# A change to a kernel

A Trainium2 kernel in Tile. Each change is traced through the code before it is run; then its result is given, and at the end why.

## The inputs

From the reference program:

~~~python
D_MODEL = 1024
BATCH = 1
SEQ = 256
DEPTH = 1
DEC_BATCH = 1
DEC_SEQ = 1024
PAST_LEN = 128
SSD_WIDTH = D_MODEL
SSD_HEADDIM = 64
SSD_HEADS = SSD_WIDTH // SSD_HEADDIM
SSD_GROUPS = 2
SSD_HPG = SSD_HEADS // SSD_GROUPS
SSD_STATE = 128
SSD_CHUNK = 128
CONV_K = 5
CONV_CH = SSD_WIDTH + 2 * SSD_GROUPS * SSD_STATE
GLA_HEADS = 4
GLA_KEY = D_MODEL // 2
GLA_VAL = D_MODEL
GLA_DK = GLA_KEY // GLA_HEADS
GLA_DV = GLA_VAL // GLA_HEADS
GLA_LOWRANK = 16
GLA_GATE_NORM = 16.0
GLA_CHUNK = 64
MIX_WIDTH = SSD_WIDTH + GLA_VAL
IN_SIZES = (SSD_WIDTH, SSD_WIDTH, SSD_GROUPS * SSD_STATE, SSD_GROUPS * SSD_STATE, SSD_HEADS, SSD_HEADS,
            GLA_KEY, GLA_KEY, GLA_VAL, GLA_VAL, GLA_LOWRANK)
IN_PROJ = sum(IN_SIZES)
MEM_TOKENS = 256
MEM_HEADS = 4
MEM_HD = D_MODEL // MEM_HEADS
D_FF = 4 * D_MODEL
ALPHA = (2 * DEPTH) ** 0.25
BETA = (8 * DEPTH) ** -0.25
LN_EPS = 1e-5
RMS_EPS = 1e-5
kernel_name = "hybrid_ssd_gla_memory_encoder"
_first_inputs = setup_inputs
~~~

The reference program's inputs, by name, type and shape:

~~~text
x_prompt: float32 [1, 256, 1024]
x_sample: float32 [1, 1024, 1024]
mem_prompt: float32 [1, 256, 1024]
mem_sample: float32 [1, 256, 1024]
w_in: float32 [1, 1024, 5680]
conv_w: float32 [1, 5, 1536]
conv_b: float32 [1, 1536]
a_log_f: float32 [1, 16]
a_log_b: float32 [1, 16]
dt_bias_f: float32 [1, 16]
dt_bias_b: float32 [1, 16]
d_skip: float32 [1, 16]
ssd_norm_g: float32 [1, 1024]
w_gk_f: float32 [1, 16, 512]
b_gk_f: float32 [1, 512]
w_gk_b: float32 [1, 16, 512]
b_gk_b: float32 [1, 512]
gla_norm_g: float32 [1, 256]
w_out: float32 [1, 2048, 1024]
ln1_g: float32 [1, 1024]
ln1_b: float32 [1, 1024]
w_mq: float32 [1, 1024, 1024]
w_mk: float32 [1, 1024, 1024]
w_mv: float32 [1, 1024, 1024]
w_mo: float32 [1, 1024, 1024]
ln2_g: float32 [1, 1024]
ln2_b: float32 [1, 1024]
w_ff1: float32 [1, 1024, 4096]
w_ff2: float32 [1, 4096, 1024]
ln3_g: float32 [1, 1024]
ln3_b: float32 [1, 1024]
~~~

## The kernel

This version passes the check below. Parts that the changes do not touch are left out, as marked.

~~~python
from contextlib import ExitStack
import concourse.bass as bass
import concourse.tile as tile
from concourse import mybir
from concourse._compat import with_exitstack
from concourse.masks import make_identity
F32 = mybir.dt.float32
F32R = mybir.dt.float32r
BF16 = mybir.dt.bfloat16
U8 = mybir.dt.uint8
AF = mybir.ActivationFunctionType
ALU = mybir.AluOpType
PSUM = bass.MemoryType.PSUM
DRAM = bass.MemoryType.DRAM
P = 128
NT = 10
TOK = NT * P
SEQS = ((0, 2), (2, 10))
FIRST = {0, 2}
LAST = {1, 9}
D = 1024
KD = D // P
ALPHA = 2.0 ** 0.25
EPS = 1e-5
WIDTHS = ((0, 256), (256, 512), (768, 512))
NIO = 8
ATANH = [1.0 / (2 * i + 1) for i in range(1, 9)]
@with_exitstack
def encoder_layer(ctx: ExitStack, tc: tile.TileContext, A, out, hook=None):
    nc = tc.nc
    PE, DVE, ACT, POOL, SP = nc.tensor, nc.vector, nc.scalar, nc.gpsimd, nc.sync
    dram = ctx.enter_context(tc.tile_pool(name="dram", bufs=1, space=DRAM))
    cst = ctx.enter_context(tc.tile_pool(name="cst", bufs=1))
    ring = ctx.enter_context(tc.tile_pool(name="ring", bufs=1))
    psum = ctx.enter_context(tc.tile_pool(name="psum", bufs=8, space=PSUM))
    ctx.enter_context(tc.manual_schedule(engines={mybir.EngineType.PE}))
    S = {}
    def scratch(name, shape):
        S[name] = dram.tile(shape, F32, name=name)
        return S[name]
# ... lines 41 to 59 left out
    d_x2 = scratch("d_x2", [NT, P, D])
    d_h = scratch("d_h", [16, P, 7, 640])
    ident = cst.tile([P, P], F32, name="ident")
    make_identity(nc, ident)
    nhalf = cst.tile([P, 1], F32, name="nhalf")
    DVE.memset(nhalf, -0.5)
    def pst(name="ps"):
        return psum.tile([P, 512], F32, tag="ps", name=name)
    def f32(ap):
        return ap.bitcast(F32)
    def pool_of(e, name, bufs=1, side=None):
        return e.enter_context(tc.tile_pool(name=name, bufs=bufs, reuse_waits="tile", side=side))
    gmix = cst.tile([P, 16], F32, name="gmix")
    def load_raw(src):
        raw = ring.tile([P, D], F32, tag="raw", name="raw", bufs=2)
        SP.dma_start(raw, src)
        return raw
    spare = []
    early_raw = []
    def wsplit(src, gain, in_spare, eng=DVE):
        raw = early_raw.pop(0) if early_raw else load_raw(src)
        w = (spare[0] if in_spare else ring).tile([P, 2, D], F32R, tag="w", name="w", bufs=spare[1] if in_spare else 6)
        if gain is None:
            ACT.activation(w[:, 0], raw, AF.Copy)
            eng.tensor_tensor(w[:, 1], raw, f32(w[:, 0]), op=ALU.subtract)
        else:
            ACT.activation(w[:, 0], raw, AF.Copy, scale=gain)
            DVE.scalar_tensor_tensor(out=w[:, 1], in0=raw, scalar=gain, in1=f32(w[:, 0]),
                                     op0=ALU.mult, op1=ALU.subtract)
        return w
# ... lines 90 to 100 left out
    def ahead(n):
        while len(ready) < min(used[0] + n, len(specs)):
            sp = specs[len(ready)]
            if sp[2] and not spare:
                return
            ready.append(wsplit(*sp))
    def weights(n, more=2):
        ahead(n + more)
        used[0] += n
        return ready[used[0] - n:used[0]]
    def ch_major(w, xh, xl, spans):
        return ch_majors([w], xh, xl, spans)[0]
    def ch_majors(ws, xh, xl, spans):
        pss = [[pst() for _ in spans] for _ in ws]
        for k in range(KD):
            for w, ps in zip(ws, pss):
                wv = w.rearrange("p s (k c) -> p s k c", k=KD)
                for i, (s, xx) in enumerate(((0, xh), (0, xl), (1, xh))):
                    for t, (o, n) in zip(ps, spans):
                        PE.matmul(t[:, :n], wv[:, s, k, :], xx[k][:, o:o + n],
                                  start=(k == 0 and i == 0), stop=(k == KD - 1 and i == 2))
        return pss
    def tok_major(ws, xh, xl, t):
        return tok_majors(ws, xh, xl, [t])[0]
    def tok_majors(ws, xh, xl, ts):
        pss = [pst() for _ in ts]
        for k in range(KD):
            wv = ws[k // 2].rearrange("p s (k c) -> p s k c", k=2)
            for t, ps in zip(ts, pss):
                sl = slice(t * P, (t + 1) * P)
                for i, (xx, s) in enumerate(((xh, 0), (xh, 1), (xl, 0))):
                    PE.matmul(ps, xx[k][:, sl], wv[:, s, k % 2, :],
                              start=(k == 0 and i == 0), stop=(k == KD - 1 and i == 2))
        return pss
    def transpose_split(src, th, tl, t):
        for h in range(2):
            ps = pst()
            for j in range(4):
                k = 4 * h + j
                PE.transpose(ps[:, j * P:(j + 1) * P], src[:, k * P:(k + 1) * P], ident)
            hv = th[:, 4 * h:4 * h + 4, t * P:(t + 1) * P]
            lv = tl[:, 4 * h:4 * h + 4, t * P:(t + 1) * P]
            pv = ps.rearrange("p (k c) -> p k c", k=4)
            ACT.activation(hv, pv, AF.Copy)
            DVE.tensor_tensor(lv, pv, f32(hv), op=ALU.subtract)
    def layer_norm(pool, r, gb, o):
        st = pool.tile([P, 2, 6], F32, tag="lnst", name="lnst")
        for h in range(2):
            DVE.bn_stats(st[:, h, :], r[:, h * 512:(h + 1) * 512])
        mv = pool.tile([P, 2], F32, tag="lnmv", name="lnmv")
        DVE.bn_aggr(mv, st)
        rs = pool.tile([P, 1], F32, tag="lnrs", name="lnrs")
        POOL.tensor_scalar_add(rs, mv[:, 1:2], EPS)
        POOL.tensor_tensor(rs, rs, nhalf, op=ALU.pow)
        DVE.scalar_tensor_tensor(out=r, in0=r, scalar=mv[:, 0:1], in1=gb[:, 0], op0=ALU.subtract, op1=ALU.mult)
        DVE.scalar_tensor_tensor(out=o, in0=r, scalar=rs, in1=gb[:, 1], op0=ALU.mult, op1=ALU.add)
    def rms_scale(pool, ss, n, width, eps):
        POOL.tensor_scalar(ss, ss, 1.0 / width, eps, op0=ALU.mult, op1=ALU.add)
        POOL.tensor_tensor(ss, ss, nhalf.to_broadcast([P, n]), op=ALU.pow)
    def parted(pool, src, tag, bufs, eng=None):
        t = pool.tile([P, 2, src.shape[-1]], F32R, tag=tag, name=tag, bufs=bufs)
        ACT.activation(t[:, 0], src, AF.Copy)
        (eng or DVE).tensor_tensor(t[:, 1], src, f32(t[:, 0]), op=ALU.subtract)
        return t
    def mm3(ps, a, b, start=True, stop=True):
        for i, (p, q) in enumerate(((0, 0), (0, 1), (1, 0))):
            PE.matmul(ps, a[:, p], b[:, q], start=start and i == 0, stop=stop and i == 2)
    esc = ExitStack()
    sc = pool_of(esc, "sc", side="right")
    tokT = {n: sc.tile([P, NT, 2, 16], F32, name=n) for n in ("dtT", "acsT", "wdT", "eaT", "aclT")}
    dec = sc.tile([P, 2, 16, NT], F32, name="dec")
    gmid = sc.tile([P, 2, 4, NT], F32, name="gmid")
    gend = sc.tile([P, 2, 4, NT], F32, name="gend")
    grat = sc.tile([P, 2, 4, NT], F32, name="grat")
    dskip = sc.tile([P, 16], F32, name="dskip")
    e1 = ExitStack()
    p1 = pool_of(e1, "p1")
    xh = p1.tile([P, KD, TOK], F32R, name="xh")
    xl = p1.tile([P, KD, TOK], F32R, name="xl")
# ... lines 180 to 183 left out
    def t5(name, dt=F32):
        return w5.tile([P, 1284], dt, tag="t5", name=name, bufs=11)
    reset = w5.tile([P, TOK + 1], BF16, name="reset")
    DVE.memset(reset, 1.0)
    DVE.memset(reset[:, 0:TOK + 1:P], 0.0)
    small = w5.tile([P, 2 + 12 * 6], F32, name="small")
# ... lines 190 to 192 left out
    wgk = w5.tile([96, 2, 4, P], F32R, name="wgk")
    lrT = w5.tile([96, TOK], F32R, name="lrT")
# ... lines 195 to 198 left out
        raw = t5("xraw")
# ... lines 200 to 211 left out
    ps, first = ch_majors(weights(2), xhk, xlk, WIDTHS)
# ... lines 213 to 225 left out
    H = slice(64, 128)
    for d in range(2):
        SP.dma_start(d_u[d], u[64 + 32 * d:80 + 32 * d, :TOK])
    Q = TOK // 4
# ... lines 230 to 239 left out
        DVE.tensor_scalar(r, e, 2.0, None, op0=ALU.add)
        DVE.reciprocal(r, r)
        DVE.tensor_tensor(s, e, r, op=ALU.mult)
        DVE.tensor_tensor(r, s, s, op=ALU.mult)
# ... lines 244 to 246 left out
        DVE.scalar_tensor_tensor(out=p, in0=p, scalar=1.0, in1=s, op0=ALU.add, op1=ALU.mult)
        DVE.tensor_scalar(uq, uq, 0.0, None, op0=ALU.max)
        DVE.scalar_tensor_tensor(out=p, in0=p, scalar=2.0, in1=uq, op0=ALU.mult, op1=ALU.add)
# ... lines 250 to 252 left out
    def dt_path():
        e_, r_, s_ = (t5(n) for n in ("dte", "dtr", "dts"))
        e, r, p = (t[H, :TOK] for t in (e_, r_, p_))
        nega = w5.tile([P, 1], F32, name="nega")
        ACT.activation(nega, alog, AF.Exp)
        DVE.tensor_scalar(nega, nega, -1.0, None, op0=ALU.mult)
        DVE.tensor_scalar(e, p, nega[H], None, op0=ALU.mult)
# ... lines 260 to 266 left out
        for d, (lo, at) in enumerate(((64, P - 1), (96, 0))):
# ... lines 268 to 272 left out
        DVE.tensor_tensor(r, r, p, op=ALU.mult)
# ... lines 274 to 324 left out
    def defer(n, f):
        later.append([n, f])
    def run_later():
        todo = []
        for e in later[:]:
            e[0] -= 1
            if e[0] == 0:
                later.remove(e)
                todo.append(e[1])
        for f in todo:
            f()
# ... lines 336 to 348 left out
    def ratios():
        for d in range(2):
            for s0, s1 in SEQS:
                if d == 0:
                    a, b = slice(s0 + 1, s1), slice(s0, s1 - 1)
                else:
                    a, b = slice(s0, s1 - 1), slice(s0 + 1, s1)
                o = grat[:, d, :, b]
                POOL.tensor_tensor(o, gend[:, d, :, b], gmid[:, d, :, b], op=ALU.subtract)
                POOL.tensor_tensor(o, o, gmid[:, d, :, a], op=ALU.add)
                ACT.activation(o, o, AF.Exp, scale=1.0 / 16.0)
    defer(3, ratios)
    NV = 4
    ws = weights(4)
    for t in range(NV):
        ps = tok_major(ws, xhk, xlk, t)
# ... lines 365 to 369 left out
    ub = [w5.tile([P, 1288], F32, name=f"ub{i}") for i in range(2)]
    for t in ub:
        POOL.memset(t, 0.0)
    OFF = {0: 2, 256: 262, 768: 774}
    def conv(b, t):
        acc = t5("cacc")
# ... lines 376 to 381 left out
        for o, (lo, n) in ((0, (0, 256)), (256, (260, 1024))):
            DVE.scalar_tensor_tensor(out=acc[:, o:o + n], in0=s[:, lo:lo + n], scalar=1.0, in1=acc[:, lo:lo + n],
                                     op0=ALU.add, op1=ALU.mult)
        sv = acc[:, :TOK].rearrange("p (c l) -> p c l", c=NT)
        if b >= 8:
            SP.dma_start(d_bc[:, :, b - 8, :].rearrange("c p l -> p c l"), sv)
        if b < 10:
            defer(3 if b < 2 else 2, lambda: conv_transposed(b, sv))
    def conv_transposed(b, sv):
        xt = t5("cxt")
        for c0, cn in ((0, 4), (4, 4), (8, 2)):
            ps = pst()
            for i in range(cn):
                PE.transpose(ps[:, i * P:(i + 1) * P], sv[:, c0 + i, :], ident)
            ACT.activation(xt[:, c0 * P:(c0 + cn) * P], ps[:, :cn * P], AF.Copy)
        dst = d_x[:, :, b * P:(b + 1) * P] if b < 8 else d_bt[:, :, b - 8, :]
        ACT.dma_start(dst.rearrange("c p l -> p c l"), xt[:, :TOK].rearrange("p (c l) -> p c l", c=NT))
    for b in range(12):
        ps = ch_major(weights(1)[0], xhk, xlk, WIDTHS)
# ... lines 401 to 407 left out
    ws = weights(4)
# ... lines 409 to 414 left out
    dfac = io.tile([P, NT, 16], F32, name="dfac")
    def load_io(src, name):
        t = io.tile([P, D], F32, tag="io", name=name, bufs=NIO)
        if src is not None:
            SP.dma_start(t, src)
        return t
    def ssd_load(c):
        b = {"x": load_io(d_x[c], "x")}
        b["cc"] = io.tile([P, 2, P], F32, tag="cc", name="cc", bufs=2)
        SP.dma_start(b["cc"], d_bc[c, :, 2:4])
        if c not in LAST:
            b["hb"] = load_io(d_hb[c], "hb")
            b["bt"] = io.tile([P, 2, P], F32, tag="bt", name="bt", bufs=2)
            SP.dma_start(b["bt"], d_bt[c])
        b["mt"] = [load_io(d_m[c][:, 8 * g:8 * g + 8], "mt") for g in range(2)]
        b["z"] = load_io(d_z[c], "z")
        return b
    eb = ExitStack()
    pb = pool_of(eb, "pb", 2)
    def ssd_xw(pool, c, d, xt):
        xw = (io.tile([P, D], F32, tag="io", name="xw", bufs=NIO) if pool is None else
              pool.tile([P, D], F32, tag="xw", name="xw", bufs=1)).rearrange("p (h e) -> p h e", h=16)
        POOL.tensor_tensor(xw, xt.rearrange("p (h e) -> p h e", h=16),
                           tokT["wdT"][:, c, d, :, None].to_broadcast([P, 16, 64]), op=ALU.mult)
        return xw.rearrange("p h e -> p (h e)")
    def ssd_state(pool, tag, bufs, c, d, h, xw, bt, parts=None):
        hn = pool.tile([P, D], F32, tag=tag, name="hs", bufs=bufs)
# ... lines 442 to 456 left out
    def gla_kT(pool, kk):
        ps = pst()
        for h in range(4):
            PE.transpose(ps[:, h * P:(h + 1) * P], kk[:, h, :], ident)
        return parted(pool, ps, "kT", 1)
    def gla_state(pool, tag, bufs, c, d, g, kT, v, inplace=False):
        gn = g if inplace and g is not None else pool.tile([P, D], F32, tag=tag, name="gs", bufs=bufs)
# ... lines 464 to 478 left out
    def back_load(c):
        xt = load_io(d_x[c], "bx")
        bt = pb.tile([P, 2, P], F32, tag="bb", name="bb")
        SP.dma_start(bt, d_bt[c])
        v = load_io(d_v[c], "bv")
        kk = pb.tile([P, 4, P], F32, tag="bk", name="bk")
        SP.dma_start(kk, d_qk[c, :, 3])
        return xt, bt, v, kk
# ... lines 487 to 506 left out
    mlow = pb.tile([P, P], F32, name="mlow", bufs=1)
    SP.dma_start(mlow, A["mlow"])
    low = pb.tile([P, P], U8, name="low", bufs=1)
    DVE.tensor_tensor(low, mlow, ident, op=ALU.subtract)
    def prepare():
        def load(c, g):
            rows = []
            for d in range(2):
                t = pb.tile([P, 8, P], F32, tag=f"row{d}", name=f"row{d}", bufs=2 - d)
                SP.dma_start(t, d_acs[c, d, 8 * g:8 * g + 8][None].to_broadcast([P, 8, P]))
                rows.append(t)
            return rows
        todo = [(c, g) for c in range(NT) for g in range(2)]
        nxt = load(0, 0)
        for i, (c, g) in enumerate(todo):
            if g == 0:
                bc = pb.tile([P, 4, P], F32, tag="bc", name="bc", bufs=1)
                SP.dma_start(bc, d_bc[c])
                yield
                cb = pb.tile([P, 2, P], F32, tag="cb", name="cb")
                cd = pb.tile([P, 2], F32, tag="cd", name="cd")
# ... lines 528 to 567 left out
    def ssd_diag(c, b, y, tmp):
        ss = io.tile([P, 2], F32, tag="ss", name="ss", bufs=2)
# ... lines 570 to 584 left out
    def early(name, n):
        return pb.tile([P, 8, P], F32, tag="row1", name=name, bufs=1).rearrange("p h l -> p (h l)")[:, :512]
    prep, back = prepare(), backward()
    cnt = 0
    EARLY = 50
    for cb in range(6):
# ... lines 591 to 594 left out
        for t in range(0 if cb else NV, NT):
# ... lines 596 to 601 left out
            ev = pb.tile([P, 512], F32, tag="ev", name="ev")
# ... lines 603 to 626 left out
    es = ExitStack()
    spare[:] = pool_of(es, "spare"), 3
    def project(mT, ws):
        ps = [pst(), pst()]
        for k in range(KD):
            for i, (a, s) in enumerate(((0, 0), (0, 1), (1, 0))):
                for j in range(2):
                    PE.matmul(ps[j], mT[:, a, k, :], ws[k][:, s, j * 512:(j + 1) * 512],
                              start=(k == 0 and i == 0), stop=(k == KD - 1 and i == 2))
        return ps
# ... lines 637 to 640 left out
    def turn(mix):
        mT = mx.tile([P, 2, KD, P], F32R, tag="mT", name="mT", bufs=1)
        transpose_split(mix, mT[:, 0], mT[:, 1], 0)
        return mT
    def ssd_out(c, mT):
        xr = mx.tile([P, D], F32, tag="acc", name="xr")
        SP.dma_start(xr, A["x"][c])
        ps = project(mT, wo)
        for j in range(2):
            sl = slice(j * 512, (j + 1) * 512)
            DVE.scalar_tensor_tensor(out=xr[:, sl], in0=xr[:, sl], scalar=ALPHA, in1=ps[j],
                                     op0=ALU.mult, op1=ALU.add)
        SP.dma_start(d_acc[c], xr)
    def late(name, n):
        return q2.tile([P, 512], F32, tag=name, name=name, bufs=n)
# ... lines 656 to 658 left out
    for c in range(NT):
        b, nxt = nxt, ssd_load(c + 1) if c + 1 < NT else None
        xw = xw_next if not c else ssd_xw(q2, c, 0, b["x"]) if c not in LAST else None
        if c:
            y = mx.tile([P, D], F32, tag="y", name="y", bufs=3)
# ... lines 664 to 681 left out
    gb1 = q3.tile([P, 2, D], F32, name="gb1", bufs=1)
    SP.dma_start(gb1, A["ln"][0][None].to_broadcast([P, 2, D]))
    mlow = q3.tile([P, P], F32, name="mlow3", bufs=1)
    SP.dma_start(mlow, A["mlow"])
    low = q3.tile([P, P], U8, name="low", bufs=1)
    DVE.tensor_tensor(low, mlow, ident, op=ALU.subtract)
    dmul = q3.tile([P, P], F32, name="dmul", bufs=1)
    SP.dma_start(dmul, A["dmul"])
    def gla_load(c):
        b = {"qk": [load_io(d_qk[c][:, 2 * d:2 * d + 2], "qk").rearrange("p (a h l) -> p a h l", a=2, h=4)
                    for d in range(2)],
             "v": load_io(d_v[c], "v")}
        if c not in LAST:
            b["gb"] = load_io(d_gb[c], "gb")
        return b
    def gla_att(b):
        att = q3.tile([P, 4, P], F32, tag="att", name="att", bufs=1)
        pa = [pst(), pst()]
        for d in range(2):
            for h in range(4):
                PE.matmul(pa[d][:, h * P:(h + 1) * P], b["qk"][d][:, 1, h, :], b["qk"][d][:, 0, h, :],
                          start=True, stop=True)
        DVE.tensor_tensor(att, pa[0].rearrange("p (h l) -> p h l", h=4), dmul[:, None, :].to_broadcast([P, 4, P]),
                          op=ALU.mult)
        DVE.copy_predicated(att, low[:, None, :].to_broadcast([P, 4, P]), pa[1].rearrange("p (h l) -> p h l", h=4))
        return parted(q3, att.rearrange("p h l -> p (h l)"), "attp", 1)
    def gla_o(b, att, gf):
        o = mx.tile([P, D], F32, tag="y", name="o", bufs=3)
        ss = q3.tile([P, 4], F32, tag="gss", name="gss")
        for hh in range(2):
# ... lines 712 to 721 left out
            for j in range(2):
                h = 2 * hh + j
                sq = q3.tile([P, 256], F32, tag="gsq", name="gsq", bufs=1)
# ... lines 725 to 732 left out
    def gla_out(c, mT):
        acc = mx.tile([P, D], F32, tag="acc", name="acc")
        SP.dma_start(acc, d_acc[c])
        ps = project(mT, wo)
        for j in range(2):
            sl = slice(j * 512, (j + 1) * 512)
            DVE.tensor_tensor(acc[:, sl], ps[j], acc[:, sl], op=ALU.add)
        layer_norm(q3, acc, gb1, acc)
        SP.dma_start(d_x1[c], acc)
# ... lines 742 to 744 left out
    for c in range(NT):
        b, nxt = nxt, gla_load(c + 1) if c + 1 < NT else None
        b["g"] = q3.tile([P, D], F32, tag="g", name="g", bufs=1)
# ... lines 748 to 770 left out
    ahead(1)
    esc.close()
    epm = ExitStack()
    pm = pool_of(epm, "pm", side="right")
    mh = pm.tile([P, KD, 512], F32R, name="mh")
    ml = pm.tile([P, KD, 512], F32R, name="ml")
    mhk = [mh[:, k, :] for k in range(KD)]
    mlk = [ml[:, k, :] for k in range(KD)]
    for j in range(4):
        hv, lv = (m[:, 2 * j:2 * j + 2, :].rearrange("p k l -> p (k l)") for m in (mh, ml))
        raw = pm.tile([P, D], F32, tag="xt", name="mraw", bufs=2)
        SP.dma_start(raw, A["memT"][j])
        ACT.activation(hv, raw, AF.Copy)
        DVE.tensor_tensor(lv, raw, f32(hv), op=ALU.subtract)
    mT = turn(prev)
    w_mk = weights(1, 0)
    x1_raw = {}
    def x1_load(t):
        x1_raw[t] = pm.tile([P, D], F32, tag="xt", name="xt", bufs=2)
        SP.dma_start(x1_raw[t], d_x1[t])
# ... lines 791 to 793 left out
    gla_out(NT - 1, mT)
    e3.close()
    emx.close()
    es.close()
    es = ExitStack()
    spare[:] = pool_of(es, "spare"), 2
    ek = ExitStack()
    pk = pool_of(ek, "pk")
    KT = pk.tile([P, 2, KD, 256], F32R, tag="KT", name="KT")
    V = pk.tile([P, 2, D], F32, tag="V", name="V")
    e4 = ExitStack()
    p4 = pool_of(e4, "p4")
    xh = p4.tile([P, KD, TOK], F32R, name="x1h")
    xl = p4.tile([P, KD, TOK], F32R, name="x1l")
    xhk = [xh[:, k, :] for k in range(KD)]
    xlk = [xl[:, k, :] for k in range(KD)]
    def x1_tile(t):
        transpose_split(x1_raw.pop(t), xh, xl, t)
        if t + 2 < NT:
            x1_load(t + 2)
    for b in range(KD):
        ps, = ch_major(weights(1)[0], mhk, mlk, ((0, 512),)) if b else (k_first,)
        ACT.activation(KT[:, 0, b, :], ps[:, 256:512], AF.Copy)
        DVE.tensor_tensor(KT[:, 1, b, :], ps[:, 256:512], f32(KT[:, 0, b, :]), op=ALU.subtract)
        st = p4.tile([P, 512], F32, tag="kst", name="kst", bufs=2)
        ACT.activation(st[:, 0:256], ps[:, 0:256], AF.Copy)
# ... lines 820 to 822 left out
    def mem_v(ws, cb, t, st):
        ps = tok_major(ws, mhk, mlk, t)
        sl = slice(cb * 512, (cb + 1) * 512)
        if t >= 2:
            ACT.activation(V[:, t - 2, sl], ps, AF.Copy)
        else:
            ACT.activation(st, ps, AF.Copy)
            ACT.dma_start(d_vm[:, t, sl], st)
    ws = weights(4)
    for t in range(4):
        mem_v(ws, 0, t, p4.tile([P, 512], F32, tag="kst", name="kst", bufs=2) if t < 2 else None)
        x1_tile(6 + t)
    for b in range(KD):
        ps = ch_major(weights(1)[0], xhk, xlk, WIDTHS)
        for pt, (o, n) in zip(ps, WIDTHS):
            st = p4.tile([P, 512], F32, tag="kst", name="kst", bufs=2)
# ... lines 839 to 844 left out
    gb2 = p7.tile([P, 2, D], F32, name="gb2", bufs=1)
    q_p = f32(p7.tile([P, 2, D], F32R, tag="qp", name="q_p", bufs=1))
    def load_q(t):
        src = d_q[t].rearrange("p k l -> p (k l)")
        if t < 2:
            SP.dma_start(q_p[:, t], src)
            return q_p[:, t]
        return parted(p7, load_raw(src), "qp", 1)
    def scores(qt, t):
        mx = p7.tile([P, 4], F32, tag="mx", name="mx")
        sm = p7.tile([P, 4], F32, tag="sm", name="sm")
        p = p7.tile([P, 4, 256], F32, tag="p", name="p", bufs=1)
# ... lines 857 to 878 left out
    def p_turned(p):
        pT = p7.tile([P, 8, P], F32, tag="pT", name="pT", bufs=1)
        for hh in range(2):
            ps = pst()
            for j in range(4):
                i = 4 * hh + j
                PE.transpose(ps[:, j * P:(j + 1) * P], p[:, i // 2, (i % 2) * P:(i % 2 + 1) * P], ident)
            ACT.activation(pT[:, 4 * hh:4 * hh + 4].rearrange("p a l -> p (a l)"), ps, AF.Copy)
        return pT
    def attend(pT, v):
        oT = p7.tile([P, 2, KD, P], F32R, tag="oT", name="oT", bufs=1)
# ... lines 890 to 902 left out
    def att_out(t, oT):
        r = p7.tile([P, D], F32, tag="r", name="r") if t < 8 else late[:, t - 8]
        SP.dma_start(r, d_x1[t])
        ps = [pst(), pst()]
        for k in range(KD):
            for i, (a, s) in enumerate(((0, 0), (0, 1), (1, 0))):
                for j in range(2):
                    PE.matmul(ps[j], oT[:, a, k, :], wm[k][:, s, j * 512:(j + 1) * 512],
                              start=(k == 0 and i == 0), stop=(k == KD - 1 and i == 2))
        for j in range(2):
            sl = slice(j * 512, (j + 1) * 512)
            DVE.scalar_tensor_tensor(out=r[:, sl], in0=r[:, sl], scalar=ALPHA, in1=ps[j], op0=ALU.mult, op1=ALU.add)
        layer_norm(p7, r, gb2, r)
        SP.dma_start(d_x2[t], r)
        return r
    p, oT, x2 = {}, {}, {}
    ws = weights(4)
    qt = load_q(0)
    kt_p = f32(p7.tile([P, 2, KD, P], F32R, tag="oT", name="kt_p", bufs=1)).rearrange("p s k l -> p (s k l)") \
        .rearrange("p (k m) -> p k m", k=KD)
    SP.dma_start(kt_p, d_kt)
    for t in range(4):
# ... lines 925 to 927 left out
        mem_v(ws, 1, t, p7.tile([P, D], F32, tag="r", name="vst")[:, :512] if t < 2 else None)
    v_p = [p7.tile([P, D], F32, tag="r", name="v_p") for _ in range(2)]
    for m in range(2):
        SP.dma_start(v_p[m], d_vm[:, m])
    epm.close()
    e9 = ExitStack()
    px = pool_of(e9, "px", side="right")
    xp = {n: px.tile([P, 2, 4, 512], F32R, name=n) for n in ("X11", "X12")}
    sr = {n: px.tile([P, 4, 512], F32, tag="sr", name=n, bufs=5) for n in ("S2", "S1", "S3", "X22", "S4")}
    pl = pool_of(e9, "pl", side="right")
    late = pl.tile([P, 2, D], F32, tag="late", name="late", bufs=1)
    def x2_turned(src, t):
        sl = slice((t // 2) * P, (t // 2 + 1) * P)
        pss = []
        for h in range(2):
            ps = pst()
            for j in range(4):
                k = 4 * h + j
                PE.transpose(ps[:, j * P:(j + 1) * P], src[:, k * P:(k + 1) * P], ident)
            pss.append(ps.rearrange("p (k c) -> p k c", k=4))
        if t % 2 == 0:
            for ps, n, m in zip(pss, ("X11", "X12"), ("S3", "S4")):
                ACT.activation(xp[n][:, 0, :, sl], ps, AF.Copy)
                DVE.tensor_tensor(xp[n][:, 1, :, sl], ps, f32(xp[n][:, 0, :, sl]), op=ALU.subtract)
                ACT.activation(sr[m][:, :, sl], ps, AF.Copy)
        else:
            x22, s1, s2, s3, s4 = (sr[n][:, :, sl] for n in ("X22", "S1", "S2", "S3", "S4"))
            ACT.activation(x22, pss[1], AF.Copy)
            DVE.tensor_tensor(s1, pss[0], x22, op=ALU.add)
            POOL.tensor_tensor(s2, s1, s3, op=ALU.subtract)
            DVE.tensor_tensor(s3, s3, pss[0], op=ALU.subtract)
            POOL.tensor_tensor(s4, s4, s2, op=ALU.subtract)
    for t in range(NT + 2):
        if 1 <= t <= NT:
            pT = p_turned(p.pop(t - 1))
        if t < NT:
            if t:
# ... lines 965 to 969 left out
            if t == 0:
                ahead(4)
                SP.dma_start(gb2, A["ln"][1][None].to_broadcast([P, 2, D]))
        if 2 <= t:
            x2[t - 2] = att_out(t - 2, oT.pop(t - 2))
        if 1 <= t <= NT:
            oT[t - 1] = attend(pT, v_p if t < 3 else (V[:, 0], V[:, 1]))
        if t == NT:
            early_raw.extend([load_raw(A["w_ff1"][i]) for i in range(2)])
        if 3 <= t < 11:
            x2_turned(x2.pop(t - 3), t - 3)
    e6.close()
    ek.close()
    es.close()
    NF = 16
    ea = ExitStack()
    pa = pool_of(ea, "pa")
    for n in ("X22", "S4", "S2", "S1", "S3"):
        xp[n] = pa.tile([P, 4, 512], F32R, name=n + "h")
    for n in ("X11", "X12"):
        xp[n] = xp[n][:, 0], xp[n][:, 1]
    ab = [pa.tile([P, 4, 640], F32, name=f"a{i}") for i in (1, 0)][::-1]
    xe = pa.tile([P, 2, KD, 256], F32R, name="x89")
    s2l = pa.tile([P, 4, 512], F32R, name="S2l")
    def ring_w():
        return ring.tile([P, 2, D], F32R, tag="w", name="w", bufs=6)
    def split_into(w, raw):
        ACT.activation(w[:, 0], raw, AF.Copy)
        DVE.tensor_tensor(w[:, 1], raw, f32(w[:, 0]), op=ALU.subtract)
    def split(raw):
        w = ring_w()
        split_into(w, raw)
        return w
    def w1_ready(j):
        a, b = (early_raw.pop(0) if early_raw else load_raw(A["w_ff1"][2 * j + i]) for i in range(2))
        wa = split(a)
        lo, hi = slice(0, 512), slice(512, 1024)
        t2 = pa.tile([P, 512], F32, tag="t2", name="t2", bufs=1)
        w2 = ring_w()
        split_into(w2[:, :, hi], b[:, lo])
        DVE.tensor_tensor(a[:, lo], b[:, lo], a[:, lo], op=ALU.subtract)
        DVE.tensor_tensor(t2, b[:, hi], a[:, lo], op=ALU.subtract)
        split_into(w2[:, :, lo], t2)
        DVE.tensor_tensor(a[:, hi], a[:, hi], t2, op=ALU.subtract)
        wt = split(a)
        DVE.tensor_tensor(b[:, lo], b[:, hi], b[:, lo], op=ALU.subtract)
        wb = split(b)
        return {"W11": (wa, 0), "W12": (w2, 512), "W21": (wa, 512), "T2": (w2, 0), "T1": (wt, 0), "T4": (wt, 512),
                "T3": (wb, 0), "W22": (wb, 512)}
    def prod(ps, w, x, start, stop):
        (wt, o), (xh, xl) = w, xp[x]
        for k in range(4):
            for i, (s, xx) in enumerate(((0, xh), (0, xl), (1, xh))):
                PE.matmul(ps, wt[:, s, o + k * P:o + (k + 1) * P], xx[:, k, :],
                          start=start and k == 0 and i == 0, stop=stop and k == 3 and i == 2, skip_group_check=True)
    def plain(ws):
        ps = pst()
        for j, names in enumerate((("W11", "W21"), ("W12", "W22"))):
            for k in range(KD):
                wt, o = ws[names[k // 4]]
                for i, (s, x) in enumerate(((0, 0), (0, 1), (1, 0))):
                    PE.matmul(ps[:, j * 256:(j + 1) * 256], wt[:, s, o + k % 4 * P:o + (k % 4 + 1) * P], xe[:, x, k, :],
                              start=k == 0 and i == 0, stop=k == KD - 1 and i == 2)
        return ps
    def x89_turned():
        for t in range(2):
            for h in range(2):
                ps = pst()
                for j in range(4):
                    k = 4 * h + j
                    PE.transpose(ps[:, j * P:(j + 1) * P], late[:, t, k * P:(k + 1) * P], ident)
                pv = ps.rearrange("p (k c) -> p k c", k=4)
                hv, lv = (xe[:, s, 4 * h:4 * h + 4, t * P:(t + 1) * P] for s in range(2))
                ACT.activation(hv, pv, AF.Copy)
                DVE.tensor_tensor(lv, pv, f32(hv), op=ALU.subtract)
    SLOT = {"H11": 0, "S3": 1, "H12": 2, "H22": 3, "S1": 4, "S2": 5, "S4": 6}
    def x_split(n):
        hi, lo = xp[n], s2l if n == "S2" else px.tile([P, 4, 512], F32R, tag="sr", name=n + "l", bufs=5)
        xp[n] = hi, lo
        ACT.activation(hi, sr[n], AF.Copy)
        DVE.tensor_tensor(lo, sr[n], f32(hi), op=ALU.subtract)
    def ff1(j, ws):
        a = ab[j % 2]
        m = slice(0, 512)
        first = j == 0
        def rest():
            ACT.activation(a[:, :, 512:640], plain(ws).rearrange("p (a l) -> p a l", a=4), AF.Relu)
        if j == NF - 1:
            rest()
        X, Y, Z = pst(), pst(), pst()
        prod(X, ws["W11"], "X11", True, True)
        ACT.activation(a[:, 1, m], X, AF.Copy)
        if first:
            x_split("S1")
        prod(Y, ws["T2"], "S2", True, True)
        DVE.tensor_tensor(a[:, 2, m], Y, a[:, 1, m], op=ALU.add)
        if first:
            x_split("S3")
        prod(Z, ws["T1"], "S1", True, True)
        if first:
            x89_turned()
        prod(Y, ws["T3"], "S3", False, True)
        DVE.tensor_tensor(a[:, 3, m], Y, a[:, 1, m], op=ALU.add)
        DVE.tensor_tensor(a[:, 3, m], Z, a[:, 3, m], op=ALU.add)
        if first:
            x_split("X22")
        prod(X, ws["W21"], "X12", False, True)
        ACT.activation(a[:, 0, m], X, AF.Relu)
        prod(Y, ws["T4"], "X22", False, True)
        DVE.tensor_tensor(a[:, 1, m], Y, a[:, 1, m], op=ALU.add)
        if first:
            x_split("S4")
        prod(Z, ws["W22"], "S4", False, True)
        DVE.tensor_tensor(a[:, 2, m], Z, a[:, 2, m], op=ALU.add)
        if j < NF - 1:
            rest()
    def ff1_end(j):
        a = ab[j % 2]
        m = slice(0, 512)
        for i in (3, 1, 2):
            ACT.activation(a[:, i, m], a[:, i, m], AF.Relu)
        for i in (0, 2):
            flat = a[:, i:i + 2].rearrange("p a l -> p (a l)")
            ACT.activation(flat, flat, AF.Square)
        sv = pl.tile([P, 3, 640], F32, tag="late", name="sv", bufs=1)
        DVE.tensor_tensor(sv[:, 0], a[:, 1], a[:, 3], op=ALU.add)
        DVE.tensor_tensor(a[:, 1], a[:, 0], a[:, 1], op=ALU.subtract)
        DVE.tensor_tensor(sv[:, 1], sv[:, 0], a[:, 0], op=ALU.subtract)
        DVE.tensor_tensor(sv[:, 2], a[:, 2], sv[:, 1], op=ALU.subtract)
        SP.dma_start(d_h[j, :, 0:4], a)
        SP.dma_start(d_h[j, :, 4:7], sv)
    ws = w1_ready(0)
    x_split("S2")
    for j in range(NF):
        ff1(j, ws)
        if j:
            ff1_end(j - 1)
        if j + 1 < NF:
            ws = w1_ready(j + 1)
    ff1_end(NF - 1)
    ea.close()
    e9.close()
    eb = ExitStack()
    pb = pool_of(eb, "pb8")
    NU = NF // 2
    w2v = A["w_ff2"].rearrange("(u f b) p d -> u b p f d", u=NU, f=2)
    acc = [pb.tile([P, D], F32, name=f"acc{t}") for t in range(NT)]
    gb3 = pb.tile([P, 2, D], F32, name="gb3")
    pb.tile([P, 512], F32, name="gap")
    def h_raw(slot, u):
        raw = pb.tile([P, 2, 640], F32, tag="hr", name="hr", bufs=2)
        SP.dma_start(raw, d_h[2 * u:2 * u + 2, :, slot].rearrange("f p l -> p f l"))
        return raw
    def h_split(raw, t):
        ACT.activation(t[:, 0], raw, AF.Copy)
        DVE.tensor_tensor(t[:, 1], raw, f32(t[:, 0]), op=ALU.subtract)
        return t
    def hh_tile(n=640):
        return pb.tile([P, 2, 2, 640], F32R, tag="hh", name="hh", bufs=3)[:, :, :, :n]
    kept = {}
    def held(early):
        return pb.tile([P, 2, 512], F32, tag=f"kept{int(early)}", name="kept", bufs=(12, 4)[early])
    def loaded(t, u, b, d):
        SP.dma_start(t, w2v[u, b, :, :, d * 512:(d + 1) * 512])
        return t
    def passing():
        return pb.tile([P, 2, 512], F32, tag="w2", name="w2", bufs=2)
    def minus(o, a, b):
        DVE.tensor_tensor(o, a, b, op=ALU.subtract)
    def w2_ready(i, u):
# ... lines 1140 to 1158 left out
        else:
            src = loaded(passing(), u, 1, 0)
        return split(src.rearrange("p f d -> p (f d)"))
    ORDER = ((5, "S1", False, (1, 1)), (3, "S4", True, (0, 1)), (1, "H11", False, (0, 0)), (6, "S2", True, (0, 1)),
             (7, "S3", True, (1, 1)), (4, "H22", True, (1, 0)), (2, "H12", False, (0, 0)))
    begun = set()
    def gather(to, q, ps):
        o = acc[2 * q + to[0]][:, to[1] * 512:(to[1] + 1) * 512]
        if (to, q) in begun:
            DVE.tensor_tensor(o, ps, o, op=ALU.add)
        else:
            begun.add((to, q))
            DVE.scalar_tensor_tensor(out=o, in0=o, scalar=ALPHA, in1=ps, op0=ALU.mult, op1=ALU.add)
    def finish(t, last=False):
        r = acc[t]
        st = pb.tile([P, 2, 6], F32, tag="lnst", name="lnst", bufs=2)
        for h in (1, 0):
            DVE.bn_stats(st[:, h, :], r[:, h * 512:(h + 1) * 512])
        mv = pb.tile([P, 2], F32, tag="lnmv", name="lnmv", bufs=2)
        DVE.bn_aggr(mv, st)
        rs = pb.tile([P, 1], F32, tag="lnrs", name="lnrs", bufs=2)
        POOL.tensor_scalar_add(rs, mv[:, 1:2], EPS)
        POOL.tensor_tensor(rs, rs, nhalf, op=ALU.pow)
        parts = [slice(i * 512, (i + 1) * 512) for i in range(2)] if last else [slice(0, D)]
        for sl in parts:
            DVE.scalar_tensor_tensor(out=r[:, sl], in0=r[:, sl], scalar=mv[:, 0:1], in1=gb3[:, 0, sl],
                                     op0=ALU.subtract, op1=ALU.mult)
        for sl in parts:
            DVE.scalar_tensor_tensor(out=r[:, sl], in0=r[:, sl], scalar=rs, in1=gb3[:, 1, sl],
                                     op0=ALU.mult, op1=ALU.add)
            SP.dma_start(out[t][:, sl], r[:, sl])
    def mms(ps, h, w, f, q, start, stop):
        for i, (a, b) in enumerate(((0, 0), (0, 1), (1, 0))):
            PE.matmul(ps, h[:, a, f, q * P:(q + 1) * P], w[:, b, f * 512:(f + 1) * 512],
                      start=start and i == 0, stop=stop and i == 2, skip_group_check=True)
    steps = [(o, u) for o in ORDER for u in range(NU)]
    made = []
    def make():
        if len(made) == len(steps):
            return
        (i, n, _, _), u = steps[len(made)]
        raw = h_raw(SLOT[n], u)
        w = w2_ready(i, u)
        if i != 2 or u < 2:
            h, e = h_split(raw, hh_tile()), None
        else:
            h = h_split(raw[:, :, 0:384], hh_tile(384))
            e = h_split(raw[:, :, 384:640], pb.tile([P, 2, 2, 256], F32R, tag="kept0", name="he", bufs=12))
        made.append((h, w, e))
    make()
    make()
    for s, ((i, n, on, to), u) in enumerate(steps):
        h, w, e = made[s]
        if u == 0 and not on:
            pss = [pst() for _ in range(5)]
        for f in range(2):
            for q in range(5 if e is None else 3):
                mms(pss[q], h, w, f, q, not on and u == 0 and f == 0, u == NU - 1 and f == 1)
        if u == NU - 1:
            for q in range(5 if i != 2 else 3):
                gather(to, q, pss[q])
            if i == 4:
                for q in range(5):
                    finish(2 * q + 1)
            if i == 2:
                for q in range(3):
                    finish(2 * q)
        make()
        if s == 1:
            for t in range(NT):
                SP.dma_start(acc[t], d_x2[t])
            SP.dma_start(gb3, A["ln"][2][None].to_broadcast([P, 2, D]))
    for q in (3, 4):
        for u in range(2, NU):
            h, w, e = made[len(steps) - NU + u]
            for f in range(2):
                mms(pss[q], e, w, f, q - 3, False, u == NU - 1 and f == 1)
        gather(to, q, pss[q])
        finish(2 * q, q == 4)
    eb.close()
    if hook is not None:
        hook(S)
def layout(inputs):
# ... lines 1242 to 1246 left out
    w = a["w_in"]
    z, xs, bm, cm, dtf, dtb, q, k, v, g, lr = np.split(
        w, np.cumsum([1024, 1024, 256, 256, 16, 16, 512, 512, 1024, 1024])[:], axis=1)
    def ch(m):
        n = m.shape[1] // P
        return np.ascontiguousarray(m.reshape(KD, P, n, P).transpose(2, 1, 0, 3)).reshape(n, P, KD * P)
    def tok(m):
        n = m.shape[1] // 512
        return np.ascontiguousarray(m.reshape(KD // 2, 2, P, n, 512).transpose(3, 0, 2, 1, 4)).reshape(n, KD // 2, P, 1024)
# ... lines 1256 to 1295 left out
def kernel(**inputs):
# ... lines 1297 to 1301 left out
    A = {
        k: nc.dram_tensor(f"in_{k}", v.shape, mybir.dt.from_np(v.dtype), kind="ExternalInput").ap()
        for k, v in arrays.items()
    }
    out = nc.dram_tensor("out", [NT, P, D], F32, kind="ExternalOutput").ap()
# ... lines 1307 to 1312 left out
~~~

## The check

Each version is built for the chip and then run in the instruction-level simulator with its race detector on. The run must end, and the outputs must be finite and agree with the reference within bounds. A version can fail by a data race, a semaphore race, a deadlock, NaN or inf, wrong values, a read of memory that it has not written, or a refusal by the build. The simulator fills memory that was never written with NaN and refuses most reads of bytes that still belong to an earlier tile. Tile gives a tile its slot at its first write; tiles of one tag take their slots in the order in which the code first writes them, while other ready work may be reordered; a deadlock over slots is found when the kernel is built. The race detector takes semaphore waits and drains, with what follows from them, as order. Queue order serves between TensorE's matmuls and transposes, except in the row-tile case below; on another engine it does not order a compute instruction's write after an earlier compute instruction's read, whatever the distance. It also counts as data races, when nothing orders them, two engines on one PSUM bank and 32-partition quadrant, reads included; two matmuls from different row tiles of one tiling mode into one bank and quadrant; and two Pool instructions in which different Q7 cores both read or both write the same 16 partitions, the cores being counted from each operand's start partition. A wait on an engine's compute instruction covers its earlier compute instructions. Most reads of SBUF or PSUM bytes last written under another tensor's name are refused, padding included.

## Change 1, to the kernel above

~~~diff
--- before.py
+++ after.py
@@ -795,12 +795,12 @@
     e3.close()
     emx.close()
     es.close()
-    es = ExitStack()
-    spare[:] = pool_of(es, "spare"), 2
     ek = ExitStack()
     pk = pool_of(ek, "pk")
     KT = pk.tile([P, 2, KD, 256], F32R, tag="KT", name="KT")
     V = pk.tile([P, 2, D], F32, tag="V", name="V")
+    es = ExitStack()
+    spare[:] = pool_of(es, "spare"), 2
     e4 = ExitStack()
     p4 = pool_of(e4, "p4")
     xh = p4.tile([P, KD, TOK], F32R, name="x1h")
@@ -936,6 +936,7 @@
     sr = {n: px.tile([P, 4, 512], F32, tag="sr", name=n, bufs=5) for n in ("S2", "S1", "S3", "X22", "S4")}
     pl = pool_of(e9, "pl", side="right")
     late = pl.tile([P, 2, D], F32, tag="late", name="late", bufs=1)
+    t2 = pl.tile([P, 512], F32, name="t2")
     def x2_turned(src, t):
         sl = slice((t // 2) * P, (t // 2 + 1) * P)
         pss = []
@@ -957,6 +958,35 @@
             POOL.tensor_tensor(s2, s1, s3, op=ALU.subtract)
             DVE.tensor_tensor(s3, s3, pss[0], op=ALU.subtract)
             POOL.tensor_tensor(s4, s4, s2, op=ALU.subtract)
+    def ring_w():
+        return ring.tile([P, 2, D], F32R, tag="w", name="w", bufs=6)
+    def split_into(w, raw):
+        ACT.activation(w[:, 0], raw, AF.Copy)
+        DVE.tensor_tensor(w[:, 1], raw, f32(w[:, 0]), op=ALU.subtract)
+    def split(raw):
+        w = ring_w()
+        split_into(w, raw)
+        return w
+    def w1_ready(j):
+        a, b = (early_raw.pop(0) if early_raw else load_raw(A["w_ff1"][2 * j + i]) for i in range(2))
+        wa = split(a)
+        lo, hi = slice(0, 512), slice(512, 1024)
+        w2 = ring_w()
+        split_into(w2[:, :, hi], b[:, lo])
+        DVE.tensor_tensor(a[:, lo], b[:, lo], a[:, lo], op=ALU.subtract)
+        DVE.tensor_tensor(t2, b[:, hi], a[:, lo], op=ALU.subtract)
+        split_into(w2[:, :, lo], t2)
+        DVE.tensor_tensor(a[:, hi], a[:, hi], t2, op=ALU.subtract)
+        wt = split(a)
+        DVE.tensor_tensor(b[:, lo], b[:, hi], b[:, lo], op=ALU.subtract)
+        wb = split(b)
+        return {"W11": (wa, 0), "W12": (w2, 512), "W21": (wa, 512), "T2": (w2, 0), "T1": (wt, 0), "T4": (wt, 512),
+                "T3": (wb, 0), "W22": (wb, 512)}
+    def x_split(n):
+        hi, lo = xp[n] if n == "S2" else (xp[n], px.tile([P, 4, 512], F32R, tag="sr", name=n + "l", bufs=5))
+        xp[n] = hi, lo
+        ACT.activation(hi, sr[n], AF.Copy)
+        DVE.tensor_tensor(lo, sr[n], f32(hi), op=ALU.subtract)
     for t in range(NT + 2):
         if 1 <= t <= NT:
             pT = p_turned(p.pop(t - 1))
@@ -978,44 +1008,25 @@
             early_raw.extend([load_raw(A["w_ff1"][i]) for i in range(2)])
         if 3 <= t < 11:
             x2_turned(x2.pop(t - 3), t - 3)
+        if t == NT:
+            xp["S2"] = [KT[:, i].rearrange("p k (a m) -> p (k a m)", a=2).rearrange("p (k m) -> p k m", k=4)
+                        for i in range(2)]
+            ws = w1_ready(0)
+            x_split("S2")
     e6.close()
-    ek.close()
     es.close()
     NF = 16
+    eab = ExitStack()
+    pab = pool_of(eab, "pab")
+    ab = [pab.tile([P, 4, 640], F32, name=f"a{i}") for i in (1, 0)][::-1]
+    sv = V.rearrange("p m d -> p (m d)")[:, 0:1920].rearrange("p (s l) -> p s l", s=3)
     ea = ExitStack()
     pa = pool_of(ea, "pa")
-    for n in ("X22", "S4", "S2", "S1", "S3"):
+    for n in ("S1", "S3", "X22", "S4"):
         xp[n] = pa.tile([P, 4, 512], F32R, name=n + "h")
     for n in ("X11", "X12"):
         xp[n] = xp[n][:, 0], xp[n][:, 1]
-    ab = [pa.tile([P, 4, 640], F32, name=f"a{i}") for i in (1, 0)][::-1]
-    xe = pa.tile([P, 2, KD, 256], F32R, name="x89")
-    s2l = pa.tile([P, 4, 512], F32R, name="S2l")
-    def ring_w():
-        return ring.tile([P, 2, D], F32R, tag="w", name="w", bufs=6)
-    def split_into(w, raw):
-        ACT.activation(w[:, 0], raw, AF.Copy)
-        DVE.tensor_tensor(w[:, 1], raw, f32(w[:, 0]), op=ALU.subtract)
-    def split(raw):
-        w = ring_w()
-        split_into(w, raw)
-        return w
-    def w1_ready(j):
-        a, b = (early_raw.pop(0) if early_raw else load_raw(A["w_ff1"][2 * j + i]) for i in range(2))
-        wa = split(a)
-        lo, hi = slice(0, 512), slice(512, 1024)
-        t2 = pa.tile([P, 512], F32, tag="t2", name="t2", bufs=1)
-        w2 = ring_w()
-        split_into(w2[:, :, hi], b[:, lo])
-        DVE.tensor_tensor(a[:, lo], b[:, lo], a[:, lo], op=ALU.subtract)
-        DVE.tensor_tensor(t2, b[:, hi], a[:, lo], op=ALU.subtract)
-        split_into(w2[:, :, lo], t2)
-        DVE.tensor_tensor(a[:, hi], a[:, hi], t2, op=ALU.subtract)
-        wt = split(a)
-        DVE.tensor_tensor(b[:, lo], b[:, hi], b[:, lo], op=ALU.subtract)
-        wb = split(b)
-        return {"W11": (wa, 0), "W12": (w2, 512), "W21": (wa, 512), "T2": (w2, 0), "T1": (wt, 0), "T4": (wt, 512),
-                "T3": (wb, 0), "W22": (wb, 512)}
+    xe = [pa.tile([P, KD, 256], F32R, name="x89")]
     def prod(ps, w, x, start, stop):
         (wt, o), (xh, xl) = w, xp[x]
         for k in range(4):
@@ -1028,26 +1039,24 @@
             for k in range(KD):
                 wt, o = ws[names[k // 4]]
                 for i, (s, x) in enumerate(((0, 0), (0, 1), (1, 0))):
-                    PE.matmul(ps[:, j * 256:(j + 1) * 256], wt[:, s, o + k % 4 * P:o + (k % 4 + 1) * P], xe[:, x, k, :],
+                    PE.matmul(ps[:, j * 256:(j + 1) * 256], wt[:, s, o + k % 4 * P:o + (k % 4 + 1) * P], xe[x][:, k, :],
                               start=k == 0 and i == 0, stop=k == KD - 1 and i == 2)
         return ps
     def x89_turned():
+        pss = []
         for t in range(2):
             for h in range(2):
                 ps = pst()
                 for j in range(4):
                     k = 4 * h + j
                     PE.transpose(ps[:, j * P:(j + 1) * P], late[:, t, k * P:(k + 1) * P], ident)
-                pv = ps.rearrange("p (k c) -> p k c", k=4)
-                hv, lv = (xe[:, s, 4 * h:4 * h + 4, t * P:(t + 1) * P] for s in range(2))
-                ACT.activation(hv, pv, AF.Copy)
-                DVE.tensor_tensor(lv, pv, f32(hv), op=ALU.subtract)
+                pss.append((t, h, ps.rearrange("p (k c) -> p k c", k=4)))
+        xe.append(pl.tile([P, KD, 256], F32R, tag="late", name="x89l", bufs=1))
+        for t, h, pv in pss:
+            hv, lv = (x[:, 4 * h:4 * h + 4, t * P:(t + 1) * P] for x in xe)
+            ACT.activation(hv, pv, AF.Copy)
+            DVE.tensor_tensor(lv, pv, f32(hv), op=ALU.subtract)
     SLOT = {"H11": 0, "S3": 1, "H12": 2, "H22": 3, "S1": 4, "S2": 5, "S4": 6}
-    def x_split(n):
-        hi, lo = xp[n], s2l if n == "S2" else px.tile([P, 4, 512], F32R, tag="sr", name=n + "l", bufs=5)
-        xp[n] = hi, lo
-        ACT.activation(hi, sr[n], AF.Copy)
-        DVE.tensor_tensor(lo, sr[n], f32(hi), op=ALU.subtract)
     def ff1(j, ws):
         a = ab[j % 2]
         m = slice(0, 512)
@@ -1060,7 +1069,11 @@
         prod(X, ws["W11"], "X11", True, True)
         ACT.activation(a[:, 1, m], X, AF.Copy)
         if first:
+            W = pst()
+            prod(W, ws["W21"], "X12", True, True)
             x_split("S1")
+            DVE.tensor_tensor(a[:, 0, m], W, a[:, 1, m], op=ALU.add)
+            ACT.activation(a[:, 0, m], a[:, 0, m], AF.Relu)
         prod(Y, ws["T2"], "S2", True, True)
         DVE.tensor_tensor(a[:, 2, m], Y, a[:, 1, m], op=ALU.add)
         if first:
@@ -1073,8 +1086,9 @@
         DVE.tensor_tensor(a[:, 3, m], Z, a[:, 3, m], op=ALU.add)
         if first:
             x_split("X22")
-        prod(X, ws["W21"], "X12", False, True)
-        ACT.activation(a[:, 0, m], X, AF.Relu)
+        if not first:
+            prod(X, ws["W21"], "X12", False, True)
+            ACT.activation(a[:, 0, m], X, AF.Relu)
         prod(Y, ws["T4"], "X22", False, True)
         DVE.tensor_tensor(a[:, 1, m], Y, a[:, 1, m], op=ALU.add)
         if first:
@@ -1091,31 +1105,26 @@
         for i in (0, 2):
             flat = a[:, i:i + 2].rearrange("p a l -> p (a l)")
             ACT.activation(flat, flat, AF.Square)
-        sv = pl.tile([P, 3, 640], F32, tag="late", name="sv", bufs=1)
         DVE.tensor_tensor(sv[:, 0], a[:, 1], a[:, 3], op=ALU.add)
         DVE.tensor_tensor(a[:, 1], a[:, 0], a[:, 1], op=ALU.subtract)
         DVE.tensor_tensor(sv[:, 1], sv[:, 0], a[:, 0], op=ALU.subtract)
         DVE.tensor_tensor(sv[:, 2], a[:, 2], sv[:, 1], op=ALU.subtract)
         SP.dma_start(d_h[j, :, 0:4], a)
         SP.dma_start(d_h[j, :, 4:7], sv)
-    ws = w1_ready(0)
-    x_split("S2")
     for j in range(NF):
         ff1(j, ws)
         if j:
             ff1_end(j - 1)
         if j + 1 < NF:
             ws = w1_ready(j + 1)
-    ff1_end(NF - 1)
     ea.close()
     e9.close()
     eb = ExitStack()
-    pb = pool_of(eb, "pb8")
+    pb = pool_of(eb, "pb8", side="right")
     NU = NF // 2
     w2v = A["w_ff2"].rearrange("(u f b) p d -> u b p f d", u=NU, f=2)
-    acc = [pb.tile([P, D], F32, name=f"acc{t}") for t in range(NT)]
-    gb3 = pb.tile([P, 2, D], F32, name="gb3")
-    pb.tile([P, 512], F32, name="gap")
+    gb3 = []
+    acc = []
     def h_raw(slot, u):
         raw = pb.tile([P, 2, 640], F32, tag="hr", name="hr", bufs=2)
         SP.dma_start(raw, d_h[2 * u:2 * u + 2, :, slot].rearrange("f p l -> p f l"))
@@ -1181,10 +1190,10 @@
         POOL.tensor_tensor(rs, rs, nhalf, op=ALU.pow)
         parts = [slice(i * 512, (i + 1) * 512) for i in range(2)] if last else [slice(0, D)]
         for sl in parts:
-            DVE.scalar_tensor_tensor(out=r[:, sl], in0=r[:, sl], scalar=mv[:, 0:1], in1=gb3[:, 0, sl],
+            DVE.scalar_tensor_tensor(out=r[:, sl], in0=r[:, sl], scalar=mv[:, 0:1], in1=gb3[0][:, 0, sl],
                                      op0=ALU.subtract, op1=ALU.mult)
         for sl in parts:
-            DVE.scalar_tensor_tensor(out=r[:, sl], in0=r[:, sl], scalar=rs, in1=gb3[:, 1, sl],
+            DVE.scalar_tensor_tensor(out=r[:, sl], in0=r[:, sl], scalar=rs, in1=gb3[0][:, 1, sl],
                                      op0=ALU.mult, op1=ALU.add)
             SP.dma_start(out[t][:, sl], r[:, sl])
     def mms(ps, h, w, f, q, start, stop):
@@ -1207,6 +1216,14 @@
         made.append((h, w, e))
     make()
     make()
+    gb3.append(pb.tile([P, 2, D], F32, name="gb3"))
+    ff1_end(NF - 1)
+    eab.close()
+    ek.close()
+    el = ExitStack()
+    pacc = pool_of(el, "pacc")
+    acc.extend([pacc.tile([P, D], F32, name=f"acc{t}") for t in range(NT)])
+    done = []
     for s, ((i, n, on, to), u) in enumerate(steps):
         h, w, e = made[s]
         if u == 0 and not on:
@@ -1218,16 +1235,18 @@
             for q in range(5 if i != 2 else 3):
                 gather(to, q, pss[q])
             if i == 4:
-                for q in range(5):
-                    finish(2 * q + 1)
+                done = [2 * q + 1 for q in range(5)]
             if i == 2:
                 for q in range(3):
                     finish(2 * q)
         make()
-        if s == 1:
-            for t in range(NT):
-                SP.dma_start(acc[t], d_x2[t])
-            SP.dma_start(gb3, A["ln"][2][None].to_broadcast([P, 2, D]))
+        if 1 <= s <= NT:
+            t = 2 * s - 1 if s <= 5 else 2 * s - 12
+            SP.dma_start(acc[t], d_x2[t])
+        if s == NT:
+            SP.dma_start(gb3[0], A["ln"][2][None].to_broadcast([P, 2, D]))
+        if done:
+            finish(done.pop(0))
     for q in (3, 4):
         for u in range(2, NU):
             h, w, e = made[len(steps) - NU + u]
@@ -1235,6 +1254,7 @@
                 mms(pss[q], e, w, f, q - 3, False, u == NU - 1 and f == 1)
         gather(to, q, pss[q])
         finish(2 * q, q == 4)
+    el.close()
     eb.close()
     if hook is not None:
         hook(S)
~~~

### Trace

1. Hunks in order.
 - `pk` (KT, V) opens before `spare`, both on the left.
 - `t2` [P,512] moves from `pa` into `pl`.
 - `ring_w`, `split`, `w1_ready` and `x_split` are defined earlier. S2's parts become views of KT.
 - `w1_ready(0)` and `x_split("S2")` run at t == NT.
 - `ek.close()` is delayed. `pab` holds `ab`, `sv` views V, `pa` keeps four hi tiles, and `xe` is a list.
 - `plain` indexes `xe[x]`. `x89_turned` takes four PSUM tiles and puts the low part in tag "late".
 - `ff1(0)` uses a fourth PSUM tile W.
 - `ff1_end` loses its "late" tile, and `ff1_end(15)` moves behind two `make()` calls.
 - `pb8` goes to the right, `gap` goes, and `acc` lives in `pacc`.
 - `acc` loads are spread over s = 1..10, and odd `finish` calls are spread out.

2. Pool nesting. Left: pk, spare, p4, then p7 opened in left-out lines; closes run e6, es. Then pab and pa open on pk; `ea.close()`, `eab.close()`, `ek.close()` are last-in first-out. Right: px, pl closed by e9, then pb8. pacc opens on the left and closes before `eb`. The nesting holds on each side.

3. Space in FF1, in bytes. Ring: raw 8192 + w 49152 = 57344. Printed cst: 512 + 32 + 64 = 608. Call these 57952.
 - Old: pa = 40960 + 20480 + 16384 + 8192 + 2048 = 88064. Right = 32768 + 40960 + 8192 = 81920. Total 227936.
 - New: pk 24576, pab 20480, pa 32768 + 8192 = 40960, right 81920 + 2048. Total 57952 + 24576 + 20480 + 40960 + 83968 = 227936. This equals a total that already built, so the left-out limit setting is no obstacle here.

4. Space at the tail. pb8: gb3 8192, hr 10240, hh 30720, kept 49152 + 16384, w2 8192, norm tiles 256, giving 123136. With pk and pab the total is 57952 + 45056 + 123136 = 226144, below 227936. With pacc (40960) it is smaller.

5. Space in the attention phase grows by 2048 for `t2`. Base: 57952 + 24576 + 16384 + 83968 = 182880. Printed p7 tiles: gb2, qp and oT 24576, p and pT 8192, r 4096 per buffer. With two r buffers this is 223840 plus small tiles, still under 227936. The p7 opening and parts of `scores` and `attend` are left out, so the sum stays incomplete; nothing printed exceeds the proven total.

6. Does `w1_ready(0)` at t = 10 take ring slots that `wm` still needs? `att_out(9)` runs at t = 11 and reads `wm`. Tag w has 6 ring slots, and w1_ready writes wa, w2, wt, wb. A release depends on all accessors, so wa may wait for att_out(9)'s matmuls. Those need oT[9] (attend at t = 10, earlier), wm, and two PSUM slots freed by earlier readers. None needs wa. Even with ACT and DVE kept in program order, PE passes on and releases the slots, so there is no cycle.

7. `early_raw` gets its two tiles at t == NT, before `x2_turned` and before the new block. No `load_raw` occurs at t = 11, because `load_q` serves t < NT. Both raw slots are properly owned.

8. Is S2 complete? `x2_turned` runs for t = 3..10 on source tiles 0..7; odd source tile 7 at t = 10 writes columns 384:512. The new block follows it, and all 512 columns exist.

9. KT as S2. KT[:, i] is [P,8,256], flattened to 2048 and split as 4×512: contiguous, F32R, 8192 B. ACT writes hi and DVE writes lo, both on tile KT. Last KT readers are `scores` calls for tiles under NT, in program before the t = 10 block or in the left-out `t < NT` branch that precedes it. The overwrite is a tracked write-after-read on one tile. `hi, lo = xp[n] if ... else (...)` unpacks a two-item list correctly.

10. V as sv. V has 2048 floats, of which 1920 are used as 3×640. The last `attend` is at t = 10 and `ff1_end(0)` is later. sv[:,0], [:,1] and [:,2] are all written before the DMA; the next call's writes wait on that DMA through V's history.

11. sr slots: the five tiles fill all five. `x_split("S2")` allocates none and frees S2's slot; S1's lo takes it, S3's takes S1's, X22's takes S3's, S4's takes X22's. The chain always has a free slot.

12. ff1(0) values. X = W11·X11, copied to a1. W = W21·X12 with start. a0 = relu(W + a1), equal to the former accumulated X. The DVE add reads a1 before `DVE.tensor_tensor(a[:, 1, m], Y, ...)` rewrites it. The add has one PSUM input, which is legal. For j ≥ 1, `if not first` keeps the old accumulation.

13. PSUM in ff1(0). Slots go to X, W, Y, Z, then four transposes: at most 8 of 8. Can `x89l` hold them? It needs `late` released; its readers are the four transposes (all have slots) and the d_x2 stores. Its first write is the DVE low part, after those reads. No transpose waits for an evacuation of a sibling, and the pst in `rest()` comes after the splits. No slot cycle forms.

14. `xe` has both members before `plain` at j = 0, where `rest()` is at the end. x89 and x89l are each written for both t and h, covering 8×256. No later tile takes tag late, so none has to wait for x89l, which is read up to j = 15, where `rest()` runs first.

15. t2 is now one tile, not one per call. ACT and DVE read it in `split_into(w2[:, :, lo], t2)`, then `a[:, hi]` is updated. The next call's write waits on these through ordinary tracking.

16. Tail. `make()` twice reads d_h rows 0:2 and 2:4, written by ff1_end(0..3). Row 15 is needed for u = 7, made during s = 5, after `ff1_end(NF - 1)`. ab and V are still open there. w2_ready is partly left out; its printed end uses pb8 and ring only.

17. acc loads: s = 1..5 give 1,3,5,7,9; s = 6..10 give 0,2,4,6,8. The first gather at s = 7 targets (1,1), the odd ones, loaded by s = 5. The next gather, s = 15, targets even ones, loaded by s = 10. gb3 is loaded at s = 10. acc bytes reuse KT, V and ab; reuse waits and the DMA first write cover them.

18. finish: i == 4 ends at s = 47, and pops occur at s = 47..51, before 55. The later H12 gathers go to (0,0), even tiles, so odd rows are complete. q = 0..2 finish at s = 55, q = 3,4 after. All ten outputs are stored once.

19. Weighing. No value, slot or ownership fault appears. The riskiest new access is S2 written into KT while attention drains; its closing line is `if t == NT:` placed after the last scores and x2_turned, on one tracked tile. The residual doubt is 2 KiB in the attention phase and the left-out lines. The forecast is that the version passes.

Verdict before the run: it passes the check (chance of passing: 84 in 100).

### Result

The version passed the check.

## Why change 1 passed

A near version read memory that it had not written, or went out of bounds:

~~~text
RuntimeError: Attempt to read data for sbuf tensor acc7_15078 (id: 1335) accessed memory that's potentially conflicting with
  - a1_12168 (line 1021, id: 1213)
~~~

From that version to this one:

~~~diff
--- before.py
+++ after.py
@@ -1242,5 +1242,6 @@
         make()
         if 1 <= s <= NT:
-            SP.dma_start(acc[s - 1], d_x2[s - 1])
+            t = 2 * s - 1 if s <= 5 else 2 * s - 12
+            SP.dma_start(acc[t], d_x2[t])
         if s == NT:
             SP.dma_start(gb3[0], A["ln"][2][None].to_broadcast([P, 2, D]))
~~~

The tightest place is the spread-out loading of `acc`. The parent issued all ten loads at `s == 1`. Here one load goes out per step, after that step's gather. `ORDER` starts with target (1, 1), and `u == NU - 1` first holds at s = 7, so `gather` then reads `acc[1]`, 3, 5, 7 and 9. The line `t = 2 * s - 1 if s <= 5 else 2 * s - 12` loads exactly those at s = 1 to 5. The even tiles come at s = 6 to 10, before the gather at s = 15.

The near version loaded `acc[s - 1]`, so before the gather of s = 7 only `acc[0]` to `acc[5]` were loaded. `acc[7]` came at s = 8 and `acc[9]` at s = 10. Its message names `acc7` as the tile read, over bytes of `a1`. The offsets agree: behind KT and V (24576 B), `a1` likely spans 24576 to 34816, and `acc7` in `pacc` likely spans 28672 to 32768.

The deciding rule is the check's own, shown by the message: for most reads, this one included, a tile must be written under its own name before it is read. Tile orders recorded accesses, but cannot supply a load that the code places after its reader.

On a chip. No chip run of this version is shown, and a pass in the simulator leaves that open.

The trace in hindsight. Step 17 decided it: odd tiles loaded by s = 5 and read at s = 7, even ones by s = 10 and read at s = 15. Step 19 ranked S2 in KT as riskier, yet step 17 had closed the place where the near version fell.

Step 13 is false in "its readers are the four transposes": `x89_turned` issues 2 × 2 × 4 = 16 transposes into four PSUM tiles, and `layer_norm` also reads `late`. The absence of a cycle stands.

Steps 5, 6 and 9 rested partly on left-out lines (the `p7` opening, `wm`, `scores`). The pass settles the space doubt and shows no build deadlock or simulator conflict there.

To carry over. When one bulk load of accumulators is spread over loop steps, write out the load step and the first read step of each tile, including whether the load stands before or after the read within a step.
